# A change to a kernel

A Trainium2 kernel in raw Bass. Each change is traced through the code before it is run; then its result is given, and at the end why.

## The inputs

From the reference program:

~~~python
D_MODEL = 1024
BATCH = 1
SEQ = 256
DEPTH = 2
N_HEADS = 8
HEAD_DIM = D_MODEL // N_HEADS
ROT_DIM = HEAD_DIM // 4
ROPE_THETA = 500000.0
D_FF = ((8 * D_MODEL // 3 + 255) // 256) * 256
MOBA_BLOCK = 256
MOBA_TOPK = 3
MOBA_Q_CHUNK = 64
SB_Q_BLOCK = 128
N_A_LAYERS = DEPTH // 2
N_B_LAYERS = DEPTH - N_A_LAYERS
DEEPNORM_ALPHA = (2.0 * DEPTH) ** 0.25
DEEPNORM_BETA = (8.0 * DEPTH) ** -0.25
LN_EPS = 1e-5
N_SUB = 3
NEG_INF = -1e30
kernel_name = 'yoco_moba_stickbreak_macaron_deepnorm_adaln'
_drawn_inputs = setup_inputs
def setup_inputs(seed: int = 0) -> dict:
    key = jax.random.key(seed)
    ks = jax.random.split(key, 14)
    d, f = D_MODEL, D_FF
    nrm = jax.random.normal
    return {
        'x': nrm(ks[0], (BATCH, SEQ, d), jnp.float32),
        'c': nrm(ks[1], (BATCH, d), jnp.float32),
        'w_ada': nrm(ks[2], (DEPTH, d, 3 * N_SUB * d), jnp.float32) * (0.1 * d ** -0.5),
        'b_ada': nrm(ks[3], (DEPTH, 3 * N_SUB * d), jnp.float32) * 0.01,
        'ln_g': 1.0 + 0.02 * nrm(ks[4], (DEPTH, N_SUB, d), jnp.float32),
        'ln_b': 0.02 * nrm(ks[5], (DEPTH, N_SUB, d), jnp.float32),
        'w_ffn_in': nrm(ks[6], (DEPTH, 2, d, 2 * f), jnp.float32) * d ** -0.5,
        'w_ffn_out': nrm(ks[7], (DEPTH, 2, f, d), jnp.float32) * (f ** -0.5 * DEEPNORM_BETA),
        'w_qkv_a': nrm(ks[8], (N_A_LAYERS, d, 3 * d), jnp.float32) * d ** -0.5,
        'w_q_b': nrm(ks[9], (N_B_LAYERS, d, d), jnp.float32) * d ** -0.5,
        'w_kv_ada': nrm(ks[10], (d, 2 * d), jnp.float32) * (0.1 * d ** -0.5),
        'b_kv_ada': nrm(ks[11], (2 * d,), jnp.float32) * 0.01,
        'w_kv_b': nrm(ks[12], (d, 2 * d), jnp.float32) * d ** -0.5,
        'w_o': nrm(ks[13], (DEPTH, d, d), jnp.float32) * (d ** -0.5 * DEEPNORM_BETA),
    }
def setup_inputs(seed=0):
    import zlib
    import numpy as np
    out = dict(_drawn_inputs(seed))
    spreads = {}
    factors = {'b_ada': 8.0, 'b_kv_ada': 8.0}
    for name, (base, spread) in spreads.items():
        noise = np.random.default_rng([zlib.crc32(name.encode()), seed]).standard_normal(out[name].shape)
        drawn = base * np.exp(spread * noise) if base else spread * noise
        out[name] = __import__('jax').numpy.asarray(drawn.astype(out[name].dtype))
    for name, factor in factors.items():
        out[name] = (out[name] * factor).astype(out[name].dtype)
    return out
~~~

## The kernel

This version passes the check below. Parts that the changes do not touch are left out, as marked.

~~~python
from contextlib import ExitStack
import numpy as np
import concourse.bass as bass
from concourse import mybir
F32 = mybir.dt.float32
F32R = mybir.dt.float32r
BF16 = mybir.dt.bfloat16
ACT = mybir.ActivationFunctionType
ALU = mybir.AluOpType
AX = mybir.AxisListType
P = 128
D = 1024
SEQ = 256
KT = D // P
TT = SEQ // P
HEADS = 8
DH = D // HEADS
ROT = DH // 4
DFF = 2816
STEPS = DFF // 256
LOOPS = (STEPS - 3) // 2
DEPTH = 2
ALPHA = (2.0 * DEPTH) ** 0.25
EPS = 1e-5
SCALE = DH ** -0.5
CH = 2048
RAW = 6
STAGED = 8
SPL = 3
MODS = 9
FFN_CHUNKS = 3 * STEPS
N_FFN = [0] * 4
N_FFN[0] = 0
N_QKV = N_FFN[0] + FFN_CHUNKS
N_WO = [N_QKV + 12, 0]
N_FFN[1] = N_WO[0] + 4
N_KV = N_FFN[1] + FFN_CHUNKS
N_FFN[2] = N_KV + 8
N_Q = N_FFN[2] + FFN_CHUNKS
N_WO[1] = N_Q + 4
N_FFN[3] = N_WO[1] + 4
N_ALL = N_FFN[3] + FFN_CHUNKS
KV = 2
ORDER = [(0, 0), (0, 1), (0, 3), (0, 4), (0, 6), (0, 7), (0, 2), (0, 5),
         (KV, 0), (KV, 1), (1, 0), (1, 1), (0, 8),
         (1, 3), (1, 4), (1, 6), (1, 7), (1, 2), (1, 5), (1, 8)]
UNITS = len(ORDER)
BIAS_AT = [{0: 0, KV: MODS, 1: MODS + 2}[layer] + j for layer, j in ORDER]
def unit(layer, j):
    return ORDER.index((layer, j))
H_OF = [(unit(0, 0), unit(0, 1), None),
        (unit(0, 3), unit(0, 4), 0),
        (unit(0, 6), unit(0, 7), 1),
        (unit(KV, 0), unit(KV, 1), 2),
        (unit(1, 0), unit(1, 1), None),
        (unit(1, 3), unit(1, 4), 3),
        (unit(1, 6), unit(1, 7), 4)]
GATE_OF = [unit(0, 2), unit(0, 5), unit(0, 8), unit(1, 2), unit(1, 5), unit(1, 8)]
def kept(u):
    return sum(v not in GATE_OF for v in range(u + 1))
FIRST_UNIT = [unit(0, 3), unit(KV, 0), unit(1, 3), None]
# ... lines 62 to 70 stand in the diff
H_OF_FFN = [0, 2, 4, 6]
def build(nc, x, c, w_ada, b_ada, ln_g, ln_b, w_ffn_in, w_ffn_out, w_qkv_a, w_q_b,
          w_kv_ada, b_kv_ada, w_kv_b, w_o, consts, out):
    ctx = ExitStack()
    with ctx:
        def sb(name, shape, dt=F32):
            return ctx.enter_context(nc.sbuf_tensor(name, shape, dt))
        def sem(name):
            return ctx.enter_context(nc.semaphore(name))
        raw = sb("raw", [P, RAW, CH])
        w_hi = sb("w_hi", [P, SPL, CH], F32R)
        w_lo = sb("w_lo", [P, SPL, CH], F32R)
        ada = sb("ada", [P, 2, 2, 1024])
        acc = sb("acc", [P, 1024])
        bias0 = sb("bias0", [P, 1024])
        x_sb = sb("x_sb", [P, TT, D])
        hT_hi = sb("hT_hi", [P, KT, SEQ], F32R)
        hT_lo = sb("hT_lo", [P, KT, SEQ], F32R)
        a_hi = sb("a_hi", [P, 2, 2, SEQ], F32R)
        a_lo = sb("a_lo", [P, 2, 2, SEQ], F32R)
        tmp = sb("tmp", [P, 1536])
        h_full = sb("h_full", [P, KT, P])
        gate = sb("gate", [P, D])
        g_row = sb("g_row", [P, D])
        b_row = sb("b_row", [P, D])
        qT = sb("qT", [P, HEADS, SEQ])
        kT = sb("kT", [P, HEADS, SEQ])
        v_sb = sb("v_sb", [P, TT, D])
        cst = sb("cst", [P, C_ALL])
        modT = sb("modT", [P, UNITS, KT])
        coef = sb("coef", [P, len(H_OF), 2, KT])
        rowsT = sb("rowsT", [P, 256])
        cond = sb("cond", [P, 8])
        total = sb("total", [P, TT + 1])
        nmean = sb("nmean", [P, TT])
        sq = sb("sq", [P, TT])
        sd = sb("sd", [P, TT])
        rstd = sb("rstd", [P, TT])
        neg_ones = sb("neg_ones", [P, P])
        zeros = sb("zeros", [P, 512], BF16)
        masks = sb("masks", [P, 3, P], BF16)
        eps_t = sb("eps_t", [P, 1])
        mx = sb("mx", [P, HEADS, 2])
        nmx = sb("nmx", [P, HEADS, 2])
        rs = sb("rs", [P, HEADS, 2])
        rinv = sb("rinv", [P, HEADS, 2])
        lnT = rowsT[:, 0:96].rearrange("p (r n) -> p r n", r=2)
        biasT = rowsT[:, 96:256].rearrange("p (u k) -> p u k", k=KT)
        acc0 = tmp[:, 512:1536]
        ident = cst[:, C_ID:C_ID + P]
        tri = cst[:, C_TRI:C_TRI + P]
        causal = cst[:, C_CAUSAL:C_CAUSAL + P]
        strict = cst[:, C_STRICT:C_STRICT + P]
        keep = cst[:, C_KEEP:C_KEEP + P]
# ... lines 125 to 137 stand in the diff
        gu = [psum[:, 0, :], psum[:, 1, :]]
        misc = [psum[:, 2, :], psum[:, 3, :]]
        misc2 = psum[:, 2:4, :].rearrange("p b n -> p (b n)")
        y = [psum[:, 4 + i, :] for i in range(4)]
        y_tok = [psum[:, 4 + 2 * t:6 + 2 * t, :].rearrange("p b n -> p (b n)") for t in range(TT)]
        tr_bank = [misc, y[0:2]]
        start_bank = [y[2:4], y[0:2]]
        raw_in = [sem(f"raw_in{i}") for i in range(RAW)]
        w_hi_ready = sem("w_hi_ready")
        w_lo_ready = sem("w_lo_ready")
        w_used = sem("w_used")
        ada_in = [sem(f"ada_in{i}") for i in range(2)]
        staged_in = [sem(f"staged_in{i}") for i in range(3)]
        bias_in = sem("bias_in")
        acc_steps = sem("acc_steps")
        unit_out = sem("unit_out")
        mod_ready = sem("mod_ready")
        second_half_kept = sem("second_half_kept")
        masks_ready = sem("masks_ready")
        cst_in = sem("cst_in")
        x_in = sem("x_in")
        c_in = sem("c_in")
        rows_in = sem("rows_in")
        set_up = sem("set_up")
        cond_ready = sem("cond_ready")
        rows_turned = sem("rows_turned")
        rows_ready = sem("rows_ready")
        ln_row_in = sem("ln_row_in")
        turned = sem("turned")
        h_act = sem("h_act")
        h_dve = sem("h_dve")
        h_hi_ready = sem("h_hi_ready")
        h_lo_ready = sem("h_lo_ready")
        coef_ready = sem("coef_ready")
        silu_ready = sem("silu_ready")
        a_ready = sem("a_ready")
        a_hi_ready = sem("a_hi_ready")
        a_lo_ready = sem("a_lo_ready")
        gate_ready = sem("gate_ready")
        kv_tile_done = sem("kv_tile_done")
        y_ready = sem("y_ready")
        dve_step = sem("dve_step")
        mean_ready = sem("mean_ready")
        sq_ready = sem("sq_ready")
        sd_ready = sem("sd_ready")
        xn_ready = sem("xn_ready")
        centre_done = sem("centre_done")
        x_scaled_done = sem("x_scaled_done")
# ... lines 186 to 192 stand in the diff
        exp_done = sem("exp_done")
        prob_ready = sem("prob_ready")
        probT_ready = sem("probT_ready")
        probT_kept = sem("probT_kept")
        pv_ready = sem("pv_ready")
        yT_hi_ready = sem("yT_hi_ready")
        yT_lo_ready = sem("yT_lo_ready")
        z_ready = sem("z_ready")
        abs_done = sem("abs_done")
        expn_done = sem("expn_done")
        ln1p_done = sem("ln1p_done")
        keepsum_ready = sem("keepsum_ready")
        stick_ready = sem("stick_ready")
        weight_ready = sem("weight_ready")
        def bank_of(i):
            return start_bank if i == 0 else tr_bank
        block = ctx.enter_context(nc.Block())
        def rows_by_tile(w):
            return w.rearrange("(k p) n -> p k n", p=P)
        def ada_view(w):
            return w.rearrange("(p k) n -> p k n", k=8)
        def columns_chunk(w, start):
            return [rows_by_tile(w)[:, half * 4:half * 4 + 4, bass.ds(start, 256)] for half in range(2)]
        def inner_chunk(w, start):
            return [rows_by_tile(w)[:, :, bass.ds(start + half * DFF, P)] for half in range(2)]
        def rows_chunk(w, start):
            return [rows_by_tile(w[bass.ds(start + half * P, P), :]) for half in range(2)]
        def staged(m):
            if m < RAW:
                return raw[:, m, :].rearrange("p (k n) -> p k n", k=2), raw_in[m]
            return ada[:, m % 2, :, :], staged_in[m % 2]
        PROJ = ([(N_QKV + i, w_qkv_a[0], 256 * i) for i in range(12)],
                [(N_KV + i, w_kv_b, 256 * i) for i in range(8)],
                [(N_Q + i, w_q_b[0], 256 * i) for i in range(4)])
        taken = {}
        for f in range(4):
            steps = [(1 + 2 * b + i, ((1, 1, 0))) for b in range(LOOPS) for i in range(2)] if FIRST_UNIT[f] is not None else []
            for s, counts in steps + [(STEPS - 2, (2, 1, 1))]:
                for i in range(3):
                    taken[N_FFN[f] + 3 * s + 2 + i] = counts[i]
        for i in range(2, 6):
# ... lines 234 to 236 left out
        @block.sync
        def _(sp):
# ... lines 239 to 258 left out
            def load(n, halves):
# ... lines 260 to 263 left out
                for half, src in enumerate(halves):
                    dst = raw[:, n % RAW, half * (CH // 2):(half + 1) * (CH // 2)]
# ... lines 266 to 272 left out
            def load_ffn(f):
                w_in, w_out, n = w_ffn_in[f // 2, f % 2], w_ffn_out[f // 2, f % 2], N_FFN[f]
                load(n, inner_chunk(w_in, 0))
                load(n + 1, inner_chunk(w_in, P))
                for s in range(1, STEPS):
                    load_step(w_in, w_out, n, s)
                    if f == 0 and s == 2:
                        sp.dma_start(cst[:, P:], consts[:, P:]).then_inc(cst_in, 16)
                load(n + FFN_CHUNKS - 1, rows_chunk(w_out, DFF - 256))
            def load_wo(layer):
                for j in range(4):
                    load(N_WO[layer] + j, rows_chunk(w_o[layer], 256 * j))
            sp.dma_start(cond[:, :], c.rearrange("a (p k) -> p (a k)", k=8)).then_inc(c_in, 16)
            for m in range(STAGED):
                dst, landed = staged(m)
                src = ada_view(w_ada[0])[:, 2 * (m % 4):2 * (m % 4) + 2, D * (m // 4):D * (m // 4 + 1)]
                if m < STAGED - 1:
                    sp.dma_start(dst, src).then_inc(landed, 16)
                else:
                    sp.dma_start(dst[:, 0, :], src[:, 0, :]).then_inc(landed, 16)
                    sp.dma_start(dst[:, 1, :], src[:, 1, :]).then_inc(staged_in[2], 16)
                if m == 3:
                    sp.dma_start(cst[:, 0:P], consts[:, 0:P]).then_inc(cst_in, 16)
            for t in range(TT):
                sp.dma_start(x_sb[:, t, :], x[0, t * P:(t + 1) * P, :]).then_inc(x_in, 16)
            load_ffn(0)
            for n, w, at in PROJ[0]:
                load(n, columns_chunk(w, at))
            load_wo(0)
            load_ffn(1)
            for n, w, at in PROJ[1]:
                load(n, columns_chunk(w, at))
            load_ffn(2)
            for n, w, at in PROJ[2]:
                load(n, columns_chunk(w, at))
            load_wo(1)
            load_ffn(3)
            refill(N_ALL + RAW)
            for t in range(TT):
                for half in range(2):
                    sp.wait_ge(x_ready, 2 * 5 + 2 * t + half + 1)
# ... lines 314 to 319 stand in the diff
                act.wait_ge(raw_in[n % RAW], 32 * (n // RAW + 1) + 16 + 32 * turn)
                if n >= SPL:
                    act.wait_ge(w_used, n + at - SPL + 1)
                nc.scalar.activation(w_hi[:, n % SPL, :], raw[:, n % RAW, :], ACT.Copy).then_inc(w_hi_ready, 1)
            def silu(f, n, s, t, at=0):
                act.wait_ge(w_used, (n + 3 * s - 1 if s else n) + t + 1 + at)
                nc.scalar.activation(silu_t[:, t, :], gu[t][:, 0:SEQ], ACT.Silu).then_inc(silu_ready, 1)
            def inner_hi(f, s, t, turn=0):
                act.wait_ge(a_ready, 2 * STEPS * f + 2 * s + t + 1 + 4 * turn)
                nc.scalar.activation(a_hi[:, s % 2, t, :], a_full[:, t, :], ACT.Copy).then_inc(a_hi_ready, 1)
            def ffn_step(f, n, s, at=0, turn=0):
                for t in range(2):
                    silu(f, n, s, t, at)
                    split_hi(n + 3 * s + 2 + t, at, turn)
                    inner_hi(f, s, t, turn)
                split_hi(n + 3 * s + 4, at, turn)
            def ffn(f):
                first_unit = FIRST_UNIT[f]
                n = N_FFN[f]
                ffn_step(f, n, 0)
                with act.Fori(0, LOOPS) as b:
                    for s in (1, 2):
                        ffn_step(f, n, s, at=6 * b, turn=b)
                    if first_unit is not None:
                        keep_unit(b + first_unit)
                load_ln_rows(NORM_OF_FFN[f])
                ffn_step(f, n, STEPS - 2)
                s = STEPS - 1
                silu(f, n, s, 0)
                split_hi(n + 3 * s + 2)
                inner_hi(f, s, 0)
                silu(f, n, s, 1)
                if f < 3:
                    split_hi(n + 3 * s + 3)
                inner_hi(f, s, 1)
                nc.scalar.preload_act_table(ACT.Sqrt)
                keep_gate(NORM_OF_FFN[f])
            def keep_unit(u, tiles=KT):
                act.wait_ge(unit_out, u + 1)
                for k in range(tiles):
                    src = misc[k // 4][:, (k % 4) * P:(k % 4 + 1) * P]
# ... lines 361 to 396 left out
            def h_hi_pair(i, pair):
                act.wait_ge(h_act if pair < 2 else h_dve, 3 * i + 2 + pair % 2)
                k = 2 * pair
                nc.scalar.activation(hT_hi[:, k:k + 2, P:SEQ], h_fulls[1][:, k:k + 2, :], ACT.Copy)\
# ... lines 401 to 415 left out
            def keep_yT(layer, h):
                act.wait_ge(pv_ready, HEADS * layer + h + 1)
                nc.scalar.activation(hT_hi[:, h, :], gu[h % 2][:, 0:SEQ], ACT.Copy).then_inc(yT_hi_ready, 1)
            nc.scalar.preload_act_table(ACT.Silu)
            for r, w in enumerate((ln_g, ln_b)):
                act.dma_start(tmp[0:48, r * P:(r + 1) * P], w.rearrange("l s (k p) -> (l s k) p", p=P))\
                   .then_inc(rows_in, 16)
            for block_, row, b, first, rows in ((0, 0, b_ada[0], 0, 72), (0, 72, b_kv_ada, 0, 8),
                                                (1, 0, b_kv_ada, 8, 8), (1, 8, b_ada[1], 0, 72)):
                act.dma_start(tmp[row:row + rows, (2 + block_) * P:(3 + block_) * P],
# ... lines 426 to 429 left out
            nc.scalar.activation(rowsT[:, :], misc[1][:, 0:256], ACT.Copy).then_inc(rows_ready, 1)
# ... lines 431 to 440 left out
            for i in range(8):
# ... lines 442 to 447 left out
                nc.scalar.activation((qT, kT)[i // 4][:, 2 * (i % 4):2 * (i % 4) + 2, :],
                                     gu[i % 2].rearrange("p (h t) -> p h t", h=2), ACT.Copy).then_inc(proj_kept, 1)
            nc.scalar.preload_act_table(ACT.Exp)
            def keep_v(i):
                act.wait_ge(w_used, n + 8 + i + 1)
                nc.scalar.activation(v_sb[:, :, 256 * i:256 * i + 256],
                                     gu[i % 2].rearrange("p (t n) -> p t n", t=2), ACT.Copy).then_inc(proj_kept, 1)
# ... lines 455 to 462 left out
            def keep_probT(h):
                act.wait_ge(probT_ready, h + 1)
                nc.scalar.activation(qT[:, h, :], y[2 + h % 2][:, 0:SEQ], ACT.Copy)
                nc.scalar.activation(kT[:, h, 0:P], y[2 + h % 2][:, SEQ:384], ACT.Copy).then_inc(probT_kept, 1)
# ... lines 467 to 489 left out
            for i in range(8):
# ... lines 491 to 500 left out
                if i < 4:
                    nc.scalar.activation(kT[:, 2 * i:2 * i + 2, :], gu[i % 2].rearrange("p (h t) -> p h t", h=2),
                                         ACT.Copy).then_inc(proj_kept, 1)
                else:
                    nc.scalar.activation(v_sb[:, :, 256 * (i - 4):256 * (i - 4) + 256],
                                         gu[i % 2].rearrange("p (t n) -> p t n", t=2), ACT.Copy)\
                      .then_inc(proj_kept, 1)
# ... lines 508 to 524 left out
            for i in range(4):
# ... lines 526 to 533 left out
                nc.scalar.activation(qT[:, 2 * i:2 * i + 2, :], gu[i % 2].rearrange("p (h t) -> p h t", h=2),
                                     ACT.Copy, scale=SCALE).then_inc(proj_kept, 1)
# ... lines 536 to 556 left out
        @block.vector
        def _(dve):
            steps = [0]
            def own(instruction):
                steps[0] += 1
                instruction.then_inc(dve_step, 1)
                dve.wait_ge(dve_step, steps[0])
# ... lines 564 to 567 left out
            def accumulate(u, q, gate_i=None):
# ... lines 569 to 579 left out
                for r in range(2):
# ... lines 581 to 583 left out
                    if q == 0 and r == 0:
                        if gate_i is None:
                            nc.vector.tensor_scalar(sums, src[:, r, :], factor, None, ALU.mult).then_inc(acc_steps, 1)
# ... lines 587 to 592 left out
                    nc.vector.scalar_tensor_tensor(out=sums, in0=src[:, r, :], scalar=factor, in1=base,
                                                   op0=ALU.mult, op1=ALU.add).then_inc(acc_steps, 1)
            def coefficients(i):
# ... lines 596 to 599 left out
                own(nc.vector.tensor_tensor(both, both, biasT[:, BIAS_AT[shift]:BIAS_AT[scale] + 1, :], ALU.add))
# ... lines 601 to 606 left out
                own(nc.vector.scalar_tensor_tensor(out=b, in0=modT[:, scale, :], scalar=1.0, in1=b_t,
                                                   op0=ALU.add, op1=ALU.mult))
                own(nc.vector.tensor_tensor(b, b, modT[:, shift, :], ALU.add))
                nc.vector.scalar_tensor_tensor(out=a, in0=modT[:, scale, :], scalar=1.0, in1=g_t,
                                               op0=ALU.add, op1=ALU.mult).then_inc(coef_ready, 1)
            def inner(f, s, t, turn=0):
                dve.wait_ge(silu_ready, 2 * STEPS * f + 2 * s + t + 1 + 4 * turn)
                nc.vector.tensor_tensor(a_full[:, t, :], gu[t][:, SEQ:2 * SEQ], silu_t[:, t, :], ALU.mult)\
# ... lines 615 to 651 left out
            def h_modulate(i, t, lo_too=False):
                dve.wait_ge(turned, 4 * i + 2 * t + 2)
                dve.wait_ge(coef_ready, i + 1)
                for k in range(KT // 2, KT):
                    last = nc.vector.tensor_scalar(h_fulls[t][:, k, :], bank_of(i)[t][1][:, (k - 4) * P:(k - 3) * P],
                                                   coef[:, i, 0, k:k + 1], coef[:, i, 1, k:k + 1], ALU.mult, ALU.add)
# ... lines 658 to 667 left out
            def h_lo_half(i, half):
                dve.wait_ge(h_hi_ready, 6 * i + half + 1)
                nc.vector.tensor_tensor(hT_lo[:, 4 * half:4 * half + 4, 0:P],
                                        h_fulls[0][:, 4 * half:4 * half + 4, :],
                                        hT_hi[:, 4 * half:4 * half + 4, 0:P].bitcast(F32),
                                        ALU.subtract).then_inc(h_lo_ready, 1)
            def h_lo_pair(i, pair):
                dve.wait_ge(h_hi_ready, 6 * i + 2 + pair + 1)
                k = 2 * pair
                nc.vector.tensor_tensor(hT_lo[:, k:k + 2, P:SEQ], h_fulls[1][:, k:k + 2, :],
                                        hT_hi[:, k:k + 2, P:SEQ].bitcast(F32), ALU.subtract).then_inc(h_lo_ready, 1)
            def residual(t, c0, width, part):
                cols = slice(c0, c0 + width)
                own(nc.vector.tensor_tensor(z[:, t, cols], y_tok[t][:, cols], gate[:, cols], ALU.mult))
                own(nc.vector.scalar_tensor_tensor(out=z[:, t, cols], in0=x_sb[:, t, cols], scalar=ALPHA,
                                                   in1=z[:, t, cols], op0=ALU.mult, op1=ALU.add,
                                                   accum_out=total[:, part:part + 1]))
            def residual_first(i):
# ... lines 686 to 688 left out
                nc.vector.tensor_scalar(nmean[:, 0:1], total[:, 0:1], -1.0 / D, None, ALU.mult).then_inc(mean_ready, 1)
                dve.wait_ge(y_ready, 2 * i + 2)
                residual(1, 0, D // 2, 1)
            def residual_second(i):
                dve.wait_ge(w_used, LAST_CHUNK[i] + 1)
                residual(1, D // 2, D // 2, 2)
                nc.vector.tensor_scalar(nmean[:, 1:2], total[:, 1:2], total[:, 2:3], -1.0 / D, ALU.add, ALU.mult)\
                  .then_inc(mean_ready, 1)
            def normalise(i, t):
                dve.wait_ge(sd_ready, 2 * i + t + 1)
                own(nc.vector.reciprocal(rstd[:, t:t + 1], sd[:, t:t + 1]))
                for half in range(2):
                    part = z[:, t, half * (D // 2):(half + 1) * (D // 2)]
                    nc.vector.tensor_scalar(part, part, nmean[:, t:t + 1], rstd[:, t:t + 1],
                                            ALU.add, ALU.mult).then_inc(xn_ready, 1)
            def x_scaled(i, t):
                dve.wait_ge(ln_row_in, 32 * (i + 1))
                dve.wait_ge(xn_ready, 4 * i + 2 * t + 2)
                nc.vector.tensor_tensor(x_sb[:, t, :], z[:, t, :], g_row[:, :], ALU.mult).then_inc(x_scaled_done, 1)
            def x_shifted(i, t):
                dve.wait_ge(x_scaled_done, 2 * i + t + 1)
                nc.vector.tensor_tensor(x_sb[:, t, :], x_sb[:, t, :], b_row[:, :], ALU.add).then_inc(x_ready, 1)
# ... lines 711 to 723 left out
            def last_norm(i):
                def centred(t):
                    nc.vector.scalar_tensor_tensor(out=x_sb[:, t, :], in0=z[:, t, :], scalar=nmean[:, t:t + 1],
                                                   in1=g_row[:, :], op0=ALU.add, op1=ALU.mult).then_inc(centre_done, 1)
                def scaled(t):
                    dve.wait_ge(sd_ready, 2 * i + t + 1)
                    own(nc.vector.reciprocal(rstd[:, t:t + 1], sd[:, t:t + 1]))
                    dve.wait_ge(centre_done, t + 1)
                    for half in range(2):
                        cols = slice(half * (D // 2), (half + 1) * (D // 2))
                        nc.vector.scalar_tensor_tensor(out=x_sb[:, t, cols], in0=x_sb[:, t, cols],
                                                       scalar=rstd[:, t:t + 1], in1=b_row[:, cols],
                                                       op0=ALU.mult, op1=ALU.add).then_inc(x_ready, 1)
                residual_first(i)
                dve.wait_ge(ln_row_in, 32 * (i + 1))
                dve.wait_ge(mean_ready, 2 * i + 1)
                centred(0)
                residual_second(i)
                dve.wait_ge(mean_ready, 2 * i + 2)
                centred(1)
                scaled(0)
                scaled(1)
            def keep_yT(layer, h):
                dve.wait_ge(yT_hi_ready, HEADS * layer + h + 1)
                nc.vector.tensor_tensor(hT_lo[:, h, :], gu[h % 2][:, 0:SEQ], hT_hi[:, h, :].bitcast(F32),
                                        ALU.subtract).then_inc(yT_lo_ready, 1)
            def keep_second_half(u):
                dve.wait_ge(unit_out, u + 1)
                nc.vector.reduce_sum(modT[:, u, KT // 2:KT], misc[1].rearrange("p (k n) -> p k n", n=P), AX.X)\
                  .then_inc(second_half_kept, 1)
            nc.vector.memset(eps_t[:, :], EPS)
            nc.vector.memset(neg_ones[:, :], -1.0)
            nc.vector.memset(zeros[:, :], 0.0)
            nc.vector.memset(bias0[:, :], 0.0).then_inc(set_up, 1)
            dve.wait_ge(cond_ready, 1)
            for u in range(2):
                for q in range(4):
                    accumulate(u, q)
                    if u == 1 and q == 0:
                        keep_second_half(0)
            keep_second_half(1)
            dve.wait_ge(rows_ready, 1)
            dve.wait_ge(second_half_kept, 2)
            coefficients(0)
            h_modulate(0, 0)
            h_modulate(0, 1)
            h_lo_half(0, 0)
            split_lo(0)
            for pair in range(4):
                if pair == 2:
                    h_lo_half(0, 1)
                h_lo_pair(0, pair)
            split_lo(1)
# ... lines 777 to 798 stand in the diff
                        last = nc.vector.tensor_copy(masks[:, m, :], mask)
                    last.then_inc(masks_ready, 1)
                if 2 <= i < 6:
                    accumulate(GATE_OF[1], i - 2, 1)
            def soft_max(h):
                dve.wait_ge(score_ready, h + 1)
                nc.vector.reduce_max(mx[:, h, 0:1], y[h % 2][:, 0:P], AX.X)
                own(nc.vector.reduce_max(mx[:, h, 1:2], y[h % 2][:, P:384], AX.X))
                nc.vector.tensor_scalar(nmx[:, h, :], mx[:, h, :], -SCALE, None, ALU.mult).then_inc(nmax_ready, 1)
            def soft_scale(h):
                dve.wait_ge(exp_done, h + 1)
                own(nc.vector.reciprocal(rinv[:, h, :], rs[:, h, :]))
# ... lines 811 to 821 stand in the diff
            coefficients(2)
            for h in range(4):
                keep_yT(0, h)
            split_lo(N_WO[0] + 2)
            keep_yT(0, 4)
            keep_yT(0, 5)
            split_lo(N_WO[0] + 3)
            keep_yT(0, 6)
            keep_yT(0, 7)
            split_lo(N_WO[0] + 4)
            norm(1, 2, LAST_CHUNK[1])
            ffn(1, (3,))
            norm(2, 3, LAST_CHUNK[2])
            for i in range(8):
                split_lo(N_KV + i + 2)
                if i == 2:
                    coefficients(4)
                if i == 5:
                    for t in range(TT):
                        h_modulate(4, t)
            h_lo_half(4, 0)
            for pair in range(4):
                if pair == 2:
                    h_lo_half(4, 1)
                h_lo_pair(4, pair)
            ffn(2, (5,))
            norm(3, 5, LAST_CHUNK[3])
            for i in range(3):
                split_lo(N_Q + i + 2)
                if i > 0:
                    accumulate(GATE_OF[4], i - 1, 4)
            def stick_sums(h):
                dve.wait_ge(ln1p_done, h + 1)
                if h >= 2:
                    dve.wait_ge(stick_ready, h - 1)
                own(nc.vector.scalar_tensor_tensor(out=sp_t[:, h % 2, :], in0=y[h % 4][:, 0:384], scalar=0.0,
                                                   in1=stick[:, h % 4, :], op0=ALU.max, op1=ALU.add))
                nc.vector.tensor_tensor(sp_t[:, h % 2, 0:P], sp_t[:, h % 2, 0:P], keep, ALU.mult)
                nc.vector.tensor_tensor(sp_t[:, h % 2, SEQ:384], sp_t[:, h % 2, SEQ:384], keep, ALU.mult)\
                  .then_inc(keepsum_ready, 1)
            for h in range(HEADS + 3):
# ... lines 863 to 879 left out
        @block.tensor
        def _(pe):
# ... lines 882 to 892 left out
            def w_rows(n, j, half):
                at = j * 1024 + half * 512
# ... lines 895 to 907 left out
            def turn_unit(u, sums=acc):
                pe.wait_ge(acc_steps, 8 * u + 8)
                for k in range(KT):
                    last = nc.tensor.transpose(misc[k // 4][:, (k % 4) * P:(k % 4 + 1) * P],
                                               sums[:, k * P:(k + 1) * P], ident)
                last.then_inc(unit_out, 1)
            def spread_gate(i):
                pe.wait_ge(acc_steps, 8 * GATE_OF[i] + 8)
                for half in range(2):
                    last = nc.tensor.matmul(misc[half], neg_ones[:, :], acc[:, half * 512:(half + 1) * 512],
                                            start=True, stop=True)
                last.then_inc(unit_out, 1)
            def columns_out(n, dst, inner=False, at=0, h=None):
                pe.wait_ge(w_lo_ready, n + at + 1)
                for j in range(2):
                    for k in range(KT):
                        if h is not None and j == 0 and k % 2 == 0:
                            pe.wait_ge(h_lo_ready, 6 * h + (2, 3, 5, 6)[k // 2])
                        last = three(dst[:, j * SEQ:(j + 1) * SEQ], w_cols(n, k, j, inner), h_all(k),
# ... lines 927 to 939 left out
            def stay_busy(times):
                for _ in range(times):
                    nc.tensor.matmul(gu[0], zeros[:, 0:P], zeros[:, :], start=True, stop=True)
            def first_pair(n, h, src, ready, inner=False):
# ... lines 944 to 950 left out
                for c in range(2):
                    if c == 1 and n == N_FFN[2]:
                        pe.wait_ge(proj_kept, 20)
                    columns_out(n + c, gu[c], inner, h=None if c else h)
            def add_rows(n, operand, t, first=False, last=False, halves=(0, 1)):
                for j in range(2):
                    hi, lo = operand(j, t)
                    for half in halves:
                        m = w_rows(n, j, half)
                        dst = y[2 * t + half]
# ... lines 961 to 964 left out
            def last_pair(n, operands, waits):
# ... lines 966 to 970 left out
                for half in range(2):
                    for c in range(2):
                        end = add_rows(n + c, operands[c], 1, last=c == 1, halves=(half,))
                        if half == 1:
                            end.then_inc(w_used, 1)
                    if half == 0:
# ... lines 977 to 1006 left out
                pe.wait_ge(mod_ready, kept(GATE_OF[NORM_OF_FFN[f]]))
                spread_gate(NORM_OF_FFN[f])
                last_pair(n + FFN_CHUNKS - 2, (inner(STEPS - 2), inner(STEPS - 1)),
                          (inner_done(f, STEPS - 2), inner_done(f, STEPS - 1)))
            def normed(i):
                return lambda t: (xn_ready, 4 * i + 2 * t + 1)
            def weigh_values(layer, h, first, second):
                if layer == 0:
                    pe.wait_ge(probT_kept, h + 1)
                if h >= 2:
                    pe.wait_ge(yT_lo_ready, HEADS * layer + h - 1)
                nc.tensor.matmul(gu[h % 2][:, 0:SEQ], v_sb[:, 0, h * DH:(h + 1) * DH], first, start=True, stop=False)
                nc.tensor.matmul(gu[h % 2][:, P:SEQ], v_sb[:, 1, h * DH:(h + 1) * DH], second, start=False, stop=True)\
                  .then_inc(pv_ready, 1)
            def heads_pair(j):
                return lambda jj, t: h_tok(2 * j + jj, t)
            def output_rows(layer, j):
                pe.wait_ge(yT_lo_ready, HEADS * layer + 2 * j + 2)
                pe.wait_ge(w_lo_ready, N_WO[layer] + j + 1)
                add_rows(N_WO[layer] + j, heads_pair(j), 0, first=j == 0)
                add_rows(N_WO[layer] + j, heads_pair(j), 1, first=j == 0).then_inc(w_used, 1)
            def output_end(layer):
                last_pair(N_WO[layer] + 2, (heads_pair(2), heads_pair(3)),
                          ((yT_lo_ready, HEADS * layer + 6), (yT_lo_ready, HEADS * layer + 8)))
            pe.wait_ge(set_up, 1)
            pe.wait_ge(cst_in, 16)
            pe.wait_ge(rows_in, 96)
            for r in range(2):
                last = nc.tensor.transpose(misc[1][:, 48 * r:48 * r + 48], tmp[0:48, r * P:(r + 1) * P],
                                           ident[0:48, 0:48])
            for block_ in range(2):
                last = nc.tensor.transpose(misc[1][:, 96 + 80 * block_:176 + 80 * block_],
                                           tmp[0:80, (2 + block_) * P:(3 + block_) * P], ident[0:80, 0:80])
            last.then_inc(rows_turned, 1)
            pe.wait_ge(rows_ready, 1)
            turn_unit(0, acc0)
            stay_busy(START_PRODUCTS[0])
            pe.wait_ge(mod_ready, 1)
            pe.wait_ge(second_half_kept, 1)
            turn_unit(1)
            pe.wait_ge(x_in, 16 * TT)
            turn_tile(x_sb, 0, banks=start_bank)
# ... lines 1049 to 1068 stand in the diff
                    pe.wait_ge(exp_done, h - 1)
                s = y[h % 2]
                nc.tensor.matmul(s[:, 0:P], qT[:, h, 0:P], kT[:, h, 0:P], start=True, stop=False)
                nc.tensor.matmul(s[:, 0:P], ident_b, causal_b, start=False, stop=True)
                nc.tensor.matmul(s[:, P:384], qT[:, h, P:SEQ], kT[:, h, :], start=True, stop=False)
                nc.tensor.matmul(s[:, SEQ:384], ident_b, causal_b, start=False, stop=True).then_inc(score_ready, 1)
            def turn_probs(h):
                pe.wait_ge(prob_ready, h + 1)
                if h >= 2:
                    pe.wait_ge(probT_kept, h - 1)
                for b in range(3):
                    last = nc.tensor.transpose(y[2 + h % 2][:, b * P:(b + 1) * P], prob[:, h % 2, b * P:(b + 1) * P],
                                               ident)
                last.then_inc(probT_ready, 1)
            def values_out(i):
                pe.wait_ge(proj_kept, 8 + i - 1)
                tokens_out(N_QKV + 8 + i, gu[i % 2])
            pe.wait_ge(masks_ready, 1)
# ... lines 1087 to 1094 stand in the diff
            pe.wait_ge(proj_kept, 12)
            for h in range(4):
                weigh_values(0, h, qT[:, h, :], kT[:, h, 0:P])
            spread_gate(1)
            for j in range(2):
                output_rows(0, j)
                for h in (2 * j + 4, 2 * j + 5):
                    weigh_values(0, h, qT[:, h, :], kT[:, h, 0:P])
            output_end(0)
            ffn(1, z, normed(1))
            first_pair(N_KV, 3, z, normed(2))
            for i in range(2, 8):
                if i == 4:
                    pe.wait_ge(x_ready, 2 * 2 + 2)
                    turn_tile(x_sb, 0)
                    turn_tile(x_sb, 1)
                pe.wait_ge(proj_kept, 12 + i - 1)
                if i < 4:
                    columns_out(N_KV + i, gu[i % 2])
                else:
                    tokens_out(N_KV + i, gu[i % 2], signal_first=i == 7)
            pe.wait_ge(proj_kept, 19)
            ffn(2, None, None)
            first_pair(N_Q, 5, z, normed(3))
            def stick_scores(h):
                s = y[h % 4]
                nc.tensor.matmul(s[:, 0:SEQ], kT[:, h, 0:P], qT[:, h, :], start=True, stop=True)
                nc.tensor.matmul(s[:, SEQ:384], kT[:, h, P:SEQ], qT[:, h, P:SEQ], start=False, stop=True,
                                 skip_group_check=True).then_inc(z_ready, 1)
            def stick_log_weights(h):
                pe.wait_ge(keepsum_ready, h + 1)
                s, first, second = y[h % 4], sp_t[:, h % 2, 0:SEQ], sp_t[:, h % 2, SEQ:384]
                for dst, stat, mov in ((s[:, 0:SEQ], tri, first), (s[:, P:SEQ], neg_ones[:, :], second),
                                       (s[:, SEQ:384], tri, second), (s[:, 0:P], ident_b, strict_b),
                                       (s[:, SEQ:384], ident_b, strict_b)):
                    last = nc.tensor.matmul(dst, stat, mov, start=False, stop=True, skip_group_check=True)
                last.then_inc(stick_ready, 1)
            for h in range(HEADS + 3):
                if h == 0:
                    pe.wait_ge(proj_kept, 21)
                    columns_out(N_Q + 2, gu[0])
                if h == 2:
                    pe.wait_ge(proj_kept, 22)
                    columns_out(N_Q + 3, gu[1])
                if h < HEADS:
                    pe.wait_ge(proj_kept, 21 + h // 2)
                    stick_scores(h)
                if 2 <= h <= HEADS + 1:
                    stick_log_weights(h - 2)
                if h == HEADS:
                    spread_gate(4)
                if h >= 3:
                    pe.wait_ge(weight_ready, h - 2)
                    weigh_values(1, h - 3, stick[:, (h - 3) % 4, 0:SEQ], stick[:, (h - 3) % 4, SEQ:384])
            for j in range(2):
                output_rows(1, j)
            output_end(1)
            ffn(3, z, normed(4))
_INS = ["x", "c", "w_ada", "b_ada", "ln_g", "ln_b", "w_ffn_in", "w_ffn_out", "w_qkv_a", "w_q_b",
        "w_kv_ada", "b_kv_ada", "w_kv_b", "w_o"]
def shape_constants():
    row, col = np.arange(P)[:, None], np.arange(P)[None, :]
    a = np.zeros((P, C_ALL), np.float32)
    a[:, C_ID:C_ID + P] = row == col
    a[:, C_TRI:C_TRI + P] = np.where(row >= col, -1.0, 0.0)
    a[:, C_CAUSAL:C_CAUSAL + P] = np.where(col > row, -1e30, 0.0)
    a[:, C_STRICT:C_STRICT + P] = np.where(row >= col, -1e30, 0.0)
    a[:, C_KEEP:C_KEEP + P] = row < col
    half = ROT // 2
    freq = np.power(np.float32(500000.0), -np.arange(half, dtype=np.float32) * np.float32(2.0) / np.float32(ROT))
# ... lines 1165 to 1174 stand in the diff
    from concourse.bass_utils import run_bass_kernel_spmd
    nc = bacc.Bacc("TRN2", target_bir_lowering=False, num_devices=1)
    arrays, args = {}, []
    for name in _INS:
        a = np.ascontiguousarray(inputs[name])
        arrays["in_" + name] = a
        args.append(nc.dram_tensor("in_" + name, a.shape, mybir.dt.from_np(a.dtype), kind="ExternalInput").ap())
    arrays["in_consts"] = shape_constants()
    args.append(nc.dram_tensor("in_consts", (P, C_ALL), F32, kind="ExternalInput").ap())
    args.append(nc.dram_tensor("out", (1, SEQ, D), F32, kind="ExternalOutput").ap())
    build(nc, *args)
    r = run_bass_kernel_spmd(nc, [arrays], core_ids=[0])
    return r.results[0]["out"]
~~~

## The check

Each version is built for the chip and then run in the instruction-level simulator with its race detector on. The run must end, and the outputs must be finite and agree with the reference within bounds. A version can fail by a data race, a semaphore race, a deadlock, NaN or inf, wrong values, a read of memory that it has not written, or a refusal by the build. The simulator fills memory that was never written with NaN and refuses most reads of bytes that still belong to an earlier tile.

## Change 1, to the kernel above

~~~diff
--- before.py
+++ after.py
@@ -62,9 +62,10 @@
 START_PRODUCTS = (24, 24)
 WAIT_PRODUCTS = (13, 6)
 GATE_W = [0.5, 1.0, 0.5, 0.5, 1.0, 0.5]
-C_ID, C_TRI, C_CAUSAL, C_STRICT, C_KEEP, C_COS, C_SIN, C_ROT = (
-    0, 128, 256, 384, 512, 640, 896, 1152)
-C_ALL = 1280
+C_ID, C_TRI, C_CAUSAL, C_STRICT, C_KEEP, C_COS, C_SIN = (
+    0, 128, 256, 384, 512, 640, 896)
+C_ALL = 1152
+SWAPPED = [(i + ROT // 2) % ROT for i in range(ROT)]
 NORM_OF_FFN = [0, 2, 3, 5]
 LAST_CHUNK = [N_FFN[0] + FFN_CHUNKS - 1, N_WO[0] + 3, N_FFN[1] + FFN_CHUNKS - 1,
               N_FFN[2] + FFN_CHUNKS - 1, N_WO[1] + 3, N_FFN[3] + FFN_CHUNKS - 1]
@@ -125,13 +126,12 @@
         ident_b, causal_b, strict_b = (masks[:, i, :] for i in range(3))
         cos_t = cst[0:ROT, C_COS:C_COS + SEQ]
         sin_t = cst[0:ROT, C_SIN:C_SIN + SEQ]
-        rot_m = cst[0:ROT, C_ROT:C_ROT + P]
         silu_t = tmp[:, 0:512].rearrange("p (j t) -> p j t", j=2)
         a_full = tmp[:, 512:1024].rearrange("p (j t) -> p j t", j=2)
         prob = tmp[:, 0:768].rearrange("p (j t) -> p j t", j=2)
         stick = tmp[:, :].rearrange("p (j t) -> p j t", j=4)
         sp_t = h_full[:, 0:6, :].rearrange("p (j k) t -> p j (k t)", j=2)
-        rope_t = tmp[0:ROT, 1024:1536]
+        swapped = [tmp[0:ROT, 0:512], tmp[0:ROT, 1024:1536]]
         z = qT[:, :, :].rearrange("p (t h) s -> p t (h s)", t=TT)
         h_fulls = [h_full[:, :, :], tmp[:, 0:1024].rearrange("p (k t) -> p k t", k=KT)]
         psum = ctx.enter_context(nc.psum_tensor("psum", [P, 8, 512], F32))
@@ -186,7 +186,8 @@
         x_ready = sem("x_ready")
         out_done = sem("out_done")
         proj_kept = sem("proj_kept")
-        rot_ready = sem("rot_ready")
+        swap_ready = sem("swap_ready")
+        rope_step = sem("rope_step")
         rope_done = sem("rope_done")
         score_ready = sem("score_ready")
         nmax_ready = sem("nmax_ready")
@@ -314,6 +315,22 @@
                     cols = slice(half * (D // 2), (half + 1) * (D // 2))
                     sp.dma_start(out[0, t * P:(t + 1) * P, cols], x_sb[:, t, cols]).then_inc(out_done, 16)
             sp.wait_ge(out_done, 64)
+        @block.gpsimd
+        def _(pool):
+            def rope(i):
+                own_half = (qT, kT)[i // 4][0:ROT, 2 * (i % 4):2 * (i % 4) + 2, :]
+                other = swapped[i % 2].rearrange("p (h t) -> p h t", h=2)
+                two = [ROT, 2, SEQ]
+                pool.wait_ge(swap_ready, i + 1)
+                nc.gpsimd.tensor_tensor(other, other, sin_t.unsqueeze(1).to_broadcast(two), ALU.mult)\
+                  .then_inc(rope_step, 1)
+                nc.gpsimd.tensor_tensor(own_half, own_half, cos_t.unsqueeze(1).to_broadcast(two), ALU.mult)\
+                  .then_inc(rope_step, 1)
+                pool.wait_ge(rope_step, 2 * i + 2)
+                nc.gpsimd.tensor_tensor(own_half, own_half, other, ALU.add).then_inc(rope_done, 1)
+            pool.wait_ge(cst_in, 32)
+            for i in range(8):
+                rope(i)
         @block.scalar
         def _(act):
             def split_hi(n, at=0, turn=0):
@@ -777,22 +794,17 @@
             ffn(0, (1,))
             norm(0, 1, LAST_CHUNK[0])
             n = N_QKV
-            def rope(i):
-                side = (qT, kT)[i // 4][0:ROT, 2 * (i % 4):2 * (i % 4) + 2, :]
-                two = [ROT, 2, SEQ]
-                dve.wait_ge(rot_ready, i + 1)
-                if i:
-                    dve.wait_ge(rope_done, i)
-                own(nc.vector.tensor_tensor(rope_t.rearrange("p (h t) -> p h t", h=2),
-                                            misc[i % 2][0:ROT, :].rearrange("p (h t) -> p h t", h=2),
-                                            sin_t.unsqueeze(1).to_broadcast(two), ALU.mult))
-                own(nc.vector.tensor_tensor(side, side, cos_t.unsqueeze(1).to_broadcast(two), ALU.mult))
-                nc.vector.tensor_tensor(side, side, rope_t.rearrange("p (h t) -> p h t", h=2), ALU.add)\
-                  .then_inc(rope_done, 1)
+            def swap_halves(i):
+                dve.wait_ge(proj_kept, i + 1)
+                if i >= 2:
+                    dve.wait_ge(rope_done, i - 1)
+                nc.vector.stream_shuffle(swapped[i % 2].rearrange("p (h t) -> p h t", h=2),
+                                         (qT, kT)[i // 4][0:ROT, 2 * (i % 4):2 * (i % 4) + 2, :], SWAPPED)\
+                  .then_inc(swap_ready, 1)
             for i in range(8):
                 split_lo(n + i + 2)
                 if i >= 1:
-                    rope(i - 1)
+                    swap_halves(i - 1)
                 if i == 0:
                     dve.wait_ge(cst_in, 32)
                     for m, mask in enumerate((ident, causal, strict)):
@@ -811,11 +823,10 @@
                 nc.vector.tensor_scalar(prob[:, h % 2, 0:P], prob[:, h % 2, 0:P], rinv[:, h, 0:1], None, ALU.mult)
                 nc.vector.tensor_scalar(prob[:, h % 2, P:384], prob[:, h % 2, P:384], rinv[:, h, 1:2], None,
                                         ALU.mult).then_inc(prob_ready, 1)
+            swap_halves(7)
             for i in range(4):
                 soft_max(2 * i)
                 soft_max(2 * i + 1)
-                if i == 0:
-                    rope(7)
                 soft_scale(2 * i)
                 soft_scale(2 * i + 1)
                 split_lo(n + 8 + i + 2)
@@ -1049,20 +1060,10 @@
             turn_tile(x_sb, 1, banks=start_bank)
             stay_busy(START_PRODUCTS[1])
             ffn(0, None, None)
-            def rotate(i):
-                pe.wait_ge(proj_kept, i + 1)
-                if i >= 2:
-                    pe.wait_ge(rope_done, i - 1)
-                nc.tensor.matmul(misc[i % 2], rot_m,
-                                 (qT, kT)[i // 4][0:ROT, 2 * (i % 4):2 * (i % 4) + 2, :].rearrange("p h t -> p (h t)"),
-                                 start=True, stop=True).then_inc(rot_ready, 1)
             first_pair(N_QKV, 1, z, normed(0))
-            pe.wait_ge(cst_in, 32)
-            rotate(0)
             for i in range(2, 8):
                 pe.wait_ge(proj_kept, i - 1)
                 columns_out(N_QKV + i, gu[i % 2])
-                rotate(i - 1)
             def scores(h):
                 pe.wait_ge(rope_done, 4 + h // 2 + 1)
                 if h >= 2:
@@ -1087,8 +1088,6 @@
             for i in range(4):
                 scores(2 * i)
                 scores(2 * i + 1)
-                if i == 0:
-                    rotate(7)
                 values_out(i)
                 turn_probs(2 * i)
                 turn_probs(2 * i + 1)
@@ -1165,10 +1164,7 @@
     angle = np.arange(SEQ, dtype=np.float32)[None, :] * freq.astype(np.float32)[:, None]
     for i in range(2):
         a[i * half:(i + 1) * half, C_COS:C_COS + SEQ] = np.cos(angle)
-        a[i * half:(i + 1) * half, C_SIN:C_SIN + SEQ] = np.sin(angle)
-    for i in range(half):
-        a[i + half, C_ROT + i] = -1.0
-        a[i, C_ROT + i + half] = 1.0
+        a[i * half:(i + 1) * half, C_SIN:C_SIN + SEQ] = np.sin(angle) * (1.0 if i else -1.0)
     return a
 def kernel(**inputs):
     import concourse.bacc as bacc
~~~

### Trace

**Step 1. The hunks.**
- Constants: C_ROT is dropped, C_ALL becomes 1152, and SWAPPED is a 32-entry list.
- Views: `rot_m` and `rope_t` go. `swapped` = `tmp[0:ROT, 0:512]` and `tmp[0:ROT, 1024:1536]`.
- Semaphores: `rot_ready` goes; `swap_ready` and `rope_step` come.
- New GpSimd block: `rope(i)` for i = 0..7, three `tensor_tensor` operations each.
- Vector: `rope` becomes `swap_halves`, a `stream_shuffle` from qT/kT into `swapped[i % 2]`. Number 7 moves ahead of `soft_max(0)`.
- Tensor: `rotate`, its matmuls into `misc` and its waits go, with `pe.wait_ge(cst_in, 32)`.
- `shape_constants`: the first 16 sine rows turn negative and the rotation matrix goes.

**Step 2. Arithmetic.** The old matrix had `a[i + half, C_ROT + i] = -1.0` and `a[i, C_ROT + i + half] = 1.0`. So row i < 16 received -q[i+16] and row i+16 received q[i], each times sin. SWAPPED[0] = 16, SWAPPED[15] = 31, SWAPPED[16] = 0, SWAPPED[31] = 15. Being its own inverse, the list means the same in either direction. Row 0 gets q[16] times -sin, row 16 gets q[0] times +sin. The values agree.

**Step 3. Constants and their loads.** C_COS = 640 to 896 and C_SIN = 896 to 1152 end exactly at C_ALL. The DMA `cst[:, P:]` from `consts[:, P:]` shrinks on both sides together. The pool waits `cst_in` 32, the full sum of two DMAs of 16, so both have landed.

**Step 4. Operand legality.** The shuffle uses 32 partitions from partition 0, fp32, SBUF to SBUF, shapes [32, 2, 256] on both sides. The GpSimd operands qT, kT, tmp and cst are all SBUF; none is in PSUM, which that engine cannot reach. All start at partition 0, so the vector quadrant hazard does not arise.

**Step 5. Inside `rope(i)` on GpSimd.** Can the third operation read unfinished results? Operation 1 writes `other`, operation 2 writes `own_half`, and they are disjoint. `pool.wait_ge(rope_step, 2 * i + 2)` needs 2 at i = 0, 8 at i = 3, 16 at i = 7, which is every increment issued so far. The Trainium skill's page on GPSIMD says consecutive Pool instructions are no barrier between Q7 cores. Here each row stays with its own core, and the wait is present besides.

**Step 6. Producer to shuffle to pool.** ACT writes the pair and raises `proj_kept`. `dve.wait_ge(proj_kept, i + 1)` precedes the shuffle, and `pool.wait_ge(swap_ready, i + 1)` precedes the in-place multiply. That covers both the shuffle's read of the pair and its write of `swapped`.

**Step 7. Reuse between swaps.** swap 2 rewrites `swapped[0]` after `rope_done` 1, so after rope 0. swap 6 waits 5, so after rope 4. swap 7 waits 6, so after rope 5. Two slots, two steps of distance: each reuse is covered.

**Step 8. First write of `swapped[0]` over older tenants.** `h_fulls[1]` = `tmp[:, 0:1024]` was the second token tile of h for QKV. ACT reads it in `h_hi_pair`. The vector engine's `h_lo_pair` waits `h_hi_ready` and then signals `h_lo_ready`, which `columns_out` awaits before the product can be kept. swap 0 waits `proj_kept` 1, downstream of all four pairs. The earlier `silu_t` and `a_full` are older still. No overlap here.

**Step 9. Removed tensor waits.** Did `pe.wait_ge(cst_in, 32)` protect something else? The masks come from the vector engine after its own `dve.wait_ge(cst_in, 32)`, and tensor work waits `masks_ready` before `scores`. Later uses of `tri` follow from that. The misc banks simply lose users, and the waits that went (`proj_kept`, `rope_done`) served the rotation only.

**Step 10. The last tenants of `swapped`: softmax.** `prob` = `tmp[:, 0:768]` with j = 2, so head 0 takes columns 0:384 and head 1 takes 384:768. `rope_t` lay at 1024:1536, clear of both. Now `swapped[0]`, columns 0:512 on partitions 0 to 31, overlaps all of head 0's slot and 128 columns of head 1's. Its last user is rope 6, which writes and reads it on GpSimd. Does anything hold back the first write of `prob` until `rope_done` reaches 7?

**Step 11. Following the chain to that write.**
- `scores(0)` does `pe.wait_ge(rope_done, 4 + h // 2 + 1)`, which is 5: ropes 0 to 4. `scores(1)` also needs 5.
- `soft_max(0)` waits `score_ready` 1. The vector queue has passed `swap_halves(7)`, whose wait is `rope_done` 6: ropes 0 to 5. It raises `nmax_ready`.
- The exponential fills `prob[:, 0, :]` before `exp_done`, because `soft_scale(0)` scales it in place after `dve.wait_ge(exp_done, 1)`. The ACT lines (455 to 462) are left out; the scheme needs only the maximum and slot reuse there.
- `soft_scale(0)` itself rewrites `prob[:, 0, 0:384]`. Its printed waits add only `exp_done` and the vector engine's own `dve_step`.

Rope 6 is released by `swap_ready` 7 and signals `rope_done` 7. The first printed wait for 7 is `scores(4)`, which gives 4 + 2 + 1. On the tensor queue that sits at i = 2, after `turn_probs(0)` has already waited `prob_ready` 1, so after head 0's probabilities were written.

**Step 12. Could another path give the order?** In the earlier code the rope ran on the vector queue and its scratch was elsewhere, so `prob` needed no such wait. swap 6 is still in vector order before `soft_max(0)`, but that orders only the shuffle, not the pool's operations that follow it. `proj_kept` 8 comes from ACT keeping kT pair 3 and knows nothing of rope 6. `values_out(0)` waits `proj_kept` 7. None of these carries the pool's completion. Between rope 6 and the writes of head 0's slot, and head 1's columns 384:512 likewise, no printed edge exists.

**Step 13. Remaining places.** rope 7 works in 1024:1536, outside `prob`. `scores(6)` waits `rope_done` 8, so later users of that range come after. `keep_probT(0)` overwrites qT and kT head 0, whose ropes 0 and 4 are covered by the wait for 5. No cycle appears: rope i needs only swap i, and swap i only rope i-2.

**Step 14. Weighing.** Values, operands and semaphore counts hold. The one fault is rope 6's multiply and add in `tmp[0:32, 0:512]` on GpSimd against the softmax writes of `prob` in the same bytes. The tensor queue waits for five ropes and the vector queue for six, while seven are required. In practice rope 6 may well be finished in time, so the numbers could be right, but the missing order itself should be reported as a data race. The remaining doubt is an unseen ACT wait. The forecast is a data race.

Verdict before the run: it fails with a data race (chance of passing: 10 in 100).

### Result

The version failed with a data race.

~~~text
RaceCondition: Single-core race (core 0)
WRITE(tmp) without proper synchronization with prior op WRITE(tmp) which is Pool instruction #24, but this WRITE is only synchronized with Pool instructions through #23.
Prior Instruction I-757 :  PL TensorTensor wait:S[swap_ready]>=7 out=[dt.float32@tmp_set:[[1536, 32], [1, 512]]] in=[dt.float32@tmp_set:[[1536, 32], [1, 512]], dt.float32@cst_set+896:[[1152, 32], [0, 2], [1, 256]]] op=AluOpType.mult  update:S[rope_step]++1
Current Instruction I-1082 : ACT Activation wait:S[nmax_ready]>=1 out=[dt.float32@tmp_set:[[1536, 128], [1, 128]], dt.float32@rs_set:[[16, 128], [1, 1]]] in=[dt.float32@psum_set+2048:[[4096, 128], [1, 128]], dt.float32@nmx_set:[[16, 128], [1, 1]], 0.08838834764831845, 0] func=ActivationFunctionType.Exp 
~~~

## Trying a fix

Steps 10 to 12 found it: I-757, waiting `swap_ready` >= 7, is rope 6's first multiply into `swapped[0]`; I-1082, waiting `nmax_ready` >= 1, is head 0's Exp into `prob`. A `rope_done` 7 wait before `soft_max(0)` orders both heads' writes.

~~~diff
--- before.py
+++ after.py
@@ -825,4 +825,5 @@
                                         ALU.mult).then_inc(prob_ready, 1)
             swap_halves(7)
+            dve.wait_ge(rope_done, 7)
             for i in range(4):
                 soft_max(2 * i)
~~~

`rope_done` 7 follows all three operations of rope 6, and the vector engine raises `nmax_ready` only after the new wait, so the Exp inherits the order. Rope 6 needs only `swap_ready` 7, already issued, so no cycle arises. Rope 7 works at columns 1024:1536, outside `prob`. What remains is a fault that the first one hid, perhaps tied to a left-out line or to the shuffle's values. Chance of passing: 89 in 100.

The patched version passed the check.

The pass confirms that seven ropes before `soft_max(0)` are enough order for the check; the patched version was not run on a chip. It cures the fault and gives up the overlap of rope 6 with the maxima of heads 0 and 1, which do not touch `prob` and both stand behind the new wait. A wait for 7 in `scores(0)` on the tensor queue would also do. "Rope 6 needs only `swap_ready` 7" is false: the pool also waits `cst_in` 32 and `rope_step` 14.

## Why change 1 failed

A semaphore wait orders only the work behind the count it asks for. The Trainium skill's architecture page says that engines run in parallel and that unsynchronised access to the same memory is a real hazard. Before the change, columns 1024:1536 kept the scratch clear of `prob`.

On a chip a late rope 6 could corrupt head 0's probabilities or the k rows that rope 6 rotates; not run.

The trace in hindsight. Steps 10 to 12 decided it and hold. The result settles the doubt in step 14 about an unseen ACT wait: the Exp carries only the order through rope 5.

Step 11 relied on left-out lines for the Exp's destination, but the printed in-place writes of `soft_scale(0)` supported the finding without them.

Step 13 is false in "rope i needs only swap i, and swap i only rope i-2": the pool also waits `cst_in` 32 and `rope_step` 2i+2, and each swap also waits `proj_kept` i+1. No cycle follows from these, and the patched version, with one more wait on the vector queue, ran to its end.

To carry over. When work moves from one engine's queue to another, or its scratch is re-placed over a shared buffer, find the next writer of those bytes and check that its waits, direct or through other engines, cover the last moved instruction that touches those bytes, not merely the one that released the slot.
